# A change to a kernel

A Trainium2 kernel in Tile for eight cores. Each change is traced through the code before it is run; then its result is given, and at the end why.

## The inputs

From the reference program:

~~~python
D_MODEL = 2048
BATCH = 1
SEQ = 256
DEPTH = 1
GDN_HEADS = 8
GDN_DK = 128
GDN_DV = 128
GDN_CONV = 4
GDN_CHUNK = 64
FOX_HEADS = 8
FOX_DH = 128
FOX_BLOCK = 128
MEM_LEN = 256
MEM_HEADS = 4
MEM_DH = 256
D_FF = 4 * D_MODEL
N_BRANCH = 3
EPS = 1e-6
GDN_QK = GDN_HEADS * GDN_DK
GDN_V = GDN_HEADS * GDN_DV
GDN_QKV = 2 * GDN_QK + GDN_V
FOX_W = FOX_HEADS * FOX_DH
MEM_W = MEM_HEADS * MEM_DH
IN_SPLITS = (GDN_QKV, GDN_V, GDN_HEADS, GDN_HEADS, FOX_W, FOX_W, FOX_W, FOX_HEADS, MEM_W, N_BRANCH * D_MODEL)
D_IN = 2 * GDN_QK + 2 * GDN_V + 2 * GDN_HEADS + 3 * FOX_W + FOX_HEADS + MEM_W + N_BRANCH * D_MODEL
kernel_name = "hybrid_gdn_fox_memory_block"
_drawn_inputs = setup_float32
def setup_float32(seed: int = 0) -> dict:
    key = jax.random.key(0)
    ks = jax.random.split(key, 24)
    L, D = DEPTH, D_MODEL
    nrm = lambda k, shape, fan_in: jax.random.normal(k, shape, jnp.float32) * (fan_in ** -0.5)
    gain = lambda k, shape: 1.0 + 0.02 * jax.random.normal(k, shape, jnp.float32)
    a_log = jnp.log(jax.random.uniform(ks[5], (L, GDN_HEADS), jnp.float32, 1.0, 16.0))
    dt = jnp.exp(jax.random.uniform(ks[6], (L, GDN_HEADS), jnp.float32, np.log(1e-3), np.log(1e-1)))
    dt_bias = dt + jnp.log(-jnp.expm1(-dt))
    return {
        "x": jax.random.normal(ks[0], (BATCH, SEQ, D), jnp.float32),
        "mem": jax.random.normal(ks[1], (BATCH, MEM_LEN, D), jnp.float32),
        "g_mix": gain(ks[2], (L, D)),
        "w_in": nrm(ks[3], (L, D, D_IN), D),
        "conv_w": nrm(ks[4], (L, GDN_CONV, GDN_QKV), GDN_CONV),
        "a_log": a_log,
        "dt_bias": dt_bias,
        "gdn_norm_g": gain(ks[7], (L, GDN_DV)),
        "fox_b_f": jax.random.uniform(ks[8], (L, FOX_HEADS), jnp.float32, 1.0, 4.0),
        "fox_q_norm": gain(ks[9], (L, FOX_DH)),
        "fox_k_norm": gain(ks[10], (L, FOX_DH)),
        "g_mem": gain(ks[11], (L, D)),
        "w_mem_kv": nrm(ks[12], (L, D, 2 * MEM_W), D),
        "mem_q_norm": gain(ks[13], (L, MEM_DH)),
        "mem_k_norm": gain(ks[14], (L, MEM_DH)),
        "w_up_gdn": nrm(ks[15], (L, GDN_V, D), GDN_V),
        "w_up_fox": nrm(ks[16], (L, FOX_W, D), FOX_W),
        "w_up_mem": nrm(ks[17], (L, MEM_W, D), MEM_W),
        "w_out": nrm(ks[18], (L, D, D), D),
        "g_mlp": gain(ks[19], (L, D)),
        "w_ff1": nrm(ks[20], (L, D, D_FF), D),
        "w_ff2": nrm(ks[21], (L, D_FF, D), D_FF),
    }
def setup_float32(seed=0):
    import zlib
    import numpy as np
    out = dict(_drawn_inputs(seed))
    spreads = {}
    factors = {'g_mix': 4.197,
     'gdn_norm_g': 8.0,
     'fox_q_norm': 8.0,
     'fox_k_norm': 8.0,
     'g_mem': 8.0,
     'mem_q_norm': 8.0,
     'mem_k_norm': 8.0,
     'g_mlp': 3.354}
    for name, (base, spread) in spreads.items():
        noise = np.random.default_rng([zlib.crc32(name.encode()), seed]).standard_normal(out[name].shape)
        drawn = base * np.exp(spread * noise) if base else spread * noise
        out[name] = __import__('jax').numpy.asarray(drawn.astype(out[name].dtype))
    for name, factor in factors.items():
        out[name] = (out[name] * factor).astype(out[name].dtype)
    return out
def setup_inputs():
    return {k: jnp.asarray(v).astype(jnp.bfloat16) for k, v in setup_float32(0).items()}
~~~

## The kernel

This version passes the check below. Parts that the changes do not touch are left out, as marked.

~~~python
import numpy as np
import ml_dtypes
import concourse.bass as bass
from concourse import mybir
from concourse.replica_groups import get_hbm_peer
AF = mybir.ActivationFunctionType
ALU = mybir.AluOpType
AX = mybir.AxisListType
BF = mybir.dt.bfloat16
F32 = mybir.dt.float32
ALL = ("core_a", "core_b", "hbm")
EPS = 1e-6
def input_shard_spec():
    cols3 = (None, None, ALL)
    return {
        "g_mlp": (None, ALL),
        "a_log": (None, ALL), "dt_bias": (None, ALL), "fox_b_f": (None, ALL),
        "w_up_gdn": cols3, "w_up_fox": cols3, "w_up_mem": cols3,
        "w_out": cols3, "w_ff1": cols3,
        "w_ff2": (None, ALL, None),
    }
def _tables():
# ... lines 23 to 32 left out
    for l in range(7):
        w = 1 << l
        J, I = i[:, None], i[None, :]
        b[:, 3 + l] = (I // (2 * w) == J // (2 * w)) & ((I // w) % 2 == 1) & ((J // w) % 2 == 0)
    return f, b.astype(ml_dtypes.bfloat16)
def kernel(tc, ins, outs):
    nc = tc.nc
    V, S, G, T, D = nc.vector, nc.scalar, nc.gpsimd, nc.tensor, nc.sync
    out = outs[0]
    ftab_np, btab_np = _tables()
    ftab_d = nc.inline_tensor(ftab_np, name="ftab")
# ... lines 44 to 47 left out
    with tc.sbuf_pool(name="sb", bufs=1) as sb, tc.psum_pool(name="pb", bufs=3) as pb, \
            tc.psum_pool(name="pg", bufs=3) as pg, tc.psum_pool(name="po", bufs=2) as po:
        def st(shape, dt, name, **kw):
            return sb.tile(shape, dt, name=name, **kw)
        def big(name, shape=None, dt=F32):
            return pb.tile(shape or [128, 512], dt, name=name, tag="big")
        def chain(name, shape=None, dt=F32):
            return pg.tile(shape or [128, 512], dt, name=name, tag="chain")
        def small(name, shape=None, dt=F32):
            return po.tile(shape or [128, 512], dt, name=name, tag="small")
        loads = []
        def after(i, *prev):
            for p in prev:
                tc.add_manual_dep(i.ins, p.ins.name, dep_order, reason="order")
            return i
        win_n = [3]
        def row(*insts):
            for a, b in zip(insts, insts[1:]):
                after(b, a)
        def ld(out_, in_, hold=None):
            i = D.dma_start(out=out_, in_=in_).ins
            if hold is not None:
                tc.add_manual_dep(i, hold.ins.name, dep_sync, reason="hold")
            if loads:
                tc.add_manual_dep(i, loads[-1].name, dep_order, reason="load order")
            if len(loads) >= 5:
                tc.add_manual_dep(i, loads[-win_n[0]].name, dep_sync, reason="load window")
            loads.append(i)
        class Order:
            def __init__(self, eng):
                self.eng, self.last = eng, []
            def __getattr__(self, op):
                f = getattr(self.eng, op)
                def run(*a, **k):
                    i = after(f(*a, **k), *self.last)
                    self.last = [i]
                    return i
                return run
# ... lines 86 to 92 left out
        def rows_of(src, r0, n, c0, w):
            return src[bass.ds(r0, n), bass.ds(c0, w)].rearrange("(a p) f -> p a f", p=128)
        win, wkv = ins["w_in"][0], ins["w_mem_kv"][0]
        btab = st([128, 10, 128], BF, "btab")
        ftab = st([128, 4, 128], F32, "ftab")
        ident = btab[:, 0, :]
        rows = [st([8, 128], BF, f"rows{i}") for i in range(3)]
# ... lines 100 to 106 left out
        S.dma_start(out=btab[:, 0:1, :], in_=btab_d[:, 0:1, :])
# ... lines 108 to 112 left out
        G.dma_start(out=rows[0][:], in_=gm3[bass.ds(gmine, 1024)].rearrange("(a f) -> a f", f=128))
        G.dma_start(out=rows[2][:], in_=ins["g_mem"][0][bass.ds(gmine, 1024)].rearrange("(a f) -> a f", f=128))
        G.dma_start(out=rowc[:],
                    in_=ins["conv_w"][0].rearrange("k (s f) -> k s f", s=3)[:, :, bass.ds(pidg * 128, 128)])
        hot = st([128, 8], F32, "hot")
        G.dma_start(out=hot[:], in_=eye_d[bass.ds(pidg, 1), :].to_broadcast([128, 8]))
        G.dma_start(out=rowb[0:1, :], in_=ins["gdn_norm_g"][:, :])
        G.dma_start(out=rowb[1:2, :], in_=ins["fox_q_norm"][:, :])
        G.dma_start(out=rowb[2:3, :], in_=ins["fox_k_norm"][:, :])
        G.dma_start(out=rowb[3:5, :], in_=ins["mem_q_norm"][0].rearrange("(a f) -> a f", f=128))
        G.dma_start(out=rowb[5:7, :], in_=ins["mem_k_norm"][0].rearrange("(a f) -> a f", f=128))
        G.dma_start(out=rowb[7:9, :], in_=ins["g_mlp"][0].rearrange("(a f) -> a f", f=128))
        G.dma_start(out=rows[1][:], in_=gm3[bass.ds(gtheirs, 1024)].rearrange("(a f) -> a f", f=128))
        for tt in range(2):
# ... lines 127 to 132 left out
        ld(Wqkv[:, :, 2, :], rows_of(win, mine, 1024, hp + 2048, 256))
        ld(ftab[:], ftab_d[:, :, :])
        ld(btab[:, 1:, :], btab_d[:, 1:, :])
        win_n[0] = 2
        Wm = st([128, 8, 3, 256], BF, "Wm", tag="wm")
        ld(Wm[:, :, 0, :], rows_of(win, mine, 1024, hp + 7192, 256))
        mt = st([128, 2, 1024], BF, "mt", tag="mt")
        ld(mt[:], ins["mem"][0][:, bass.ds(mine, 1024)].rearrange("(t p) f -> p t f", p=128))
        ld(Wm[:, :, 1, :], rows_of(wkv, mine, 1024, hp, 256))
        ld(Wm[:, :, 2, :], rows_of(wkv, mine, 1024, hp + 1024, 256))
# ... lines 143 to 145 left out
        for tt in range(2):
# ... lines 147 to 155 left out
        def load_ff1(j, tag):
            t = st([128, 8, 1024], BF, f"W1{j}", tag=tag)
            for i in range(4):
                r0 = 1024 * j + 256 * i
                ld(t[:, 2 * i:2 * i + 2, :], ins["w_ff1"][0, r0:r0 + 256, :].rearrange("(a p) f -> p a f", p=128))
            return t
        OT = [None] + [st([128, 8, 256], BF, f"OT{b}", tag=f"ot{b}") for b in (1, 2)]
        OA = [st([128, 8, 128], BF, f"OA{h}", tag=f"oa{h}") for h in range(2)]
        scR = st([128, 50], F32, "scR")
        kR = st([128, 256], BF, "kR")
        qvR = st([128, 2, 256], BF, "qvR")
        mR = st([128, 1024], F32, "mR", tag="mR")
        mvR = st([128, 258], F32, "mvR")
        YT = st([128, 2, 8, 256], BF, "YT")
# ... lines 170 to 172 left out
        def collective(bufs, n):
            return tc.collective(replica_groups=[list(range(8))], shared_outs=[t[:] for t in bufs], sems=n)
        def gather(cc, sems, dst, src, a2a=False):
            sem = sems.pop(0)
            pat = dict(rearrange="R p S f -> S p R f") if a2a else dict(repeat="R p f -> S p R f")
            inc = cc.remote_dma_broadcast_einops(dst, src, remote_sem=sem, **pat)
            cc.wait_inc(sem, inc, acquire=[dst])
        sent = []
        def swap(cc, sems, pairs, ns=2500):
            use = [sems.pop(0) for _ in pairs]
            for arm in tc.SwitchCoreId([mybir.EngineType.Pool], n=128):
                p = get_hbm_peer(arm.pa)
                for sem, (dst, src) in zip(use, pairs):
                    sent[:] = [cc.remote_dma(dst, src, remote_sem=sem, pid=p.peer_pid, routing_id=p.peer_routing_id,
                                             dma_engine_mask=p.peer_dma_mask)]
            for sem, (dst, _) in zip(use, pairs):
                cc.wait_inc(sem, bin(p.peer_dma_mask).count("1"), acquire=[dst], expected_ns=ns)
        with collective([OT[1], OT[2], *OA, scR, kR, qvR, mR, mvR, zvR, fR, YT, X2], 16) as cc:
            sems = list(cc.sems)
            ones = st([128, 128], BF, "ones")
            V.memset(ones[:], 1.0)
            onesf = st([128, 128], F32, "onesf")
            V.memset(onesf[:], 1.0)
            cst = st([128, 8], F32, "cst")
            V.memset(cst[:, 0:4], -0.5)
            V.memset(cst[:, 4:8], 0.5)
            gx = st([128, 24], F32, "gx")
            warm = st([128, 512], BF, "warm", tag="ctv")
            V.memset(warm[:], 0.0)
            wp = small("wp")
            for _ in range(9):
                T.matmul(wp[:], lhsT=warm[:, 0:128], rhs=warm[:], start=True, stop=True)
            def gcols(src, dst, name):
                n = src.shape[0]
                ps = small("gp" + name, [128, n], BF)
                T.transpose(ps[:], src[:], btab[:n, 0, :n])
                V.tensor_copy(dst, ps[:])
            ev = [None, None, None]
            seq = []
            def transposed(src, dst, g0, name, first=(), dfirst=(), pool=chain, VE=V, SE=S):
                for i in range(2):
                    ps = pool(f"tp{name}{i}", [128, 4, 256], BF)
                    for kb in range(4):
                        for tt in range(2):
                            c = (4 * i + kb) * 128
                            ev[2] = after(T.transpose(ps[:, kb, tt * 128:tt * 128 + 128], src[:, tt, c:c + 128], ident), *first)
                    d = dst[:, 4 * i:4 * i + 4, :]
                    g = gx[:, g0 + 4 * i:g0 + 4 * i + 4]
                    for kb in range(4):
                        if i == 0:
                            ev[0] = after(VE.tensor_scalar(d[:, kb, :], ps[:, kb, :], g[:, kb:kb + 1], None, op0=ALU.mult), *dfirst)
                        else:
                            ev[1] = SE.activation(d[:, kb, :], ps[:, kb, :], AF.Copy, scale=g[:, kb:kb + 1])
            XT = st([128, 16, 256], BF, "XT", tag="xT")
            gcols(rows[0], gx[:, 0:8], "a")
            transposed(xt[0], XT[:, 0:8, :], 0, "x0")
            scS = st([128, 50], F32, "scS")
            junk = st([128, 1024], BF, "junk")
            jund = st([128, 1024], BF, "jund", tag="MT")
            after(S.activation(junk[:], xt[0][:, 0, :], AF.Square, accum_out=scS[:, 48:49]), ev[1])
            after(V.scalar_tensor_tensor(jund[:], xt[0][:, 1, :], 1.0, xt[0][:, 1, :], op0=ALU.mult, op1=ALU.mult,
                                         accum_out=scS[:, 49:50]), ev[0])
            pj = []
            def proj_t(j, off, ps):
                mms = [T.matmul(ps[:, :256], lhsT=Wqkv[:, kb, j, bass.ds(off, 128)], rhs=XT[:, kb, :],
                                start=kb == 0, stop=kb == 7) for kb in range(8)]
                if pj:
                    after(mms[0], *pj)
                pj[:] = [mms[-1]]
                return ps
            def add_t(ps, rec):
                return T.matmul(ps, lhsT=ident, rhs=rec, start=False, stop=True, skip_group_check=True)
            sc = small("sc", [128, 2, 24])
            for tt in range(2):
                for kb in range(8):
# ... lines 248 to 250 left out
            swap(cc, sems, [(scR[:], scS[:])])
            cw = small("cw", [128, 3, 4], BF)
            for j in range(3):
                T.transpose(cw[:, j, :], rowc[:, j, :], btab[:4, 0, :4])
            cwf = st([128, 12], BF, "cwf")
            V.tensor_copy(cwf[:], cw[:].rearrange("p a f -> p (a f)"))
            dw = st([128, 12, 128], BF, "dw")
            for j in (1, 0, 2):
                V.tensor_tensor(dw[:, 4 * j:4 * j + 4, :], btab[:, 0:1, :].to_broadcast([128, 4, 128]),
                                cwf[:, 4 * j:4 * j + 4].unsqueeze(2).to_broadcast([128, 4, 128]), op=ALU.mult)
            kS = st([128, 256], BF, "kS", tag="kS")
            S.copy(kS[:], proj_t(0, oth, chain("kP"))[:, :256])
            kps = proj_t(0, own, big("kps"))
            swap(cc, sems, [(kR[:], kS[:])])
            rst = st([128, 4], F32, "rst")
            V.tensor_tensor(rst[:, 0:2], scS[:, 48:50], scR[:, 48:50], op=ALU.add)
            V.tensor_scalar(rst[:, 0:2], rst[:, 0:2], 1.0 / 2048, EPS, op0=ALU.mult, op1=ALU.add)
            m2 = st([128, 4], F32, "m2")
            V.tensor_copy(m2[:, 0:2], rst[:, 0:2])
            em = st([128, 4], F32, "em")
            V.tensor_scalar(em[:, 0:2], m2[:, 0:2], EPS, None, op0=ALU.mult)
            S.activation(rst[:, 0:2], rst[:, 0:2], AF.Ln)
            rexp = S.activation(rst[:, 0:2], rst[:, 0:2], AF.Exp, scale=-0.5)
            rx, rm = rst[:, 0:2], rst[:, 2:4]
            qvS = st([128, 2, 256], BF, "qvS")
            after(S.copy(qvS[:, 0, :], proj_t(1, oth, chain("qP"))[:, :256]), rexp)
            swap(cc, sems, [(qvR[:, 0, :], qvS[:, 0, :])])
            qps = proj_t(1, own, big("qps"))
            vcp = S.copy(qvS[:, 1, :], proj_t(2, oth, chain("vP"))[:, :256])
            rbp = small("rbp", [128, 256])
            for tt in range(2):
                mm = T.matmul(rbp[:, tt * 128:tt * 128 + 128], lhsT=rst[:, tt:tt + 1].to_broadcast([128, 128]),
                              rhs=ftab[:, 0, :], start=True, stop=True)
                after(mm, *pj)
                pj[:] = [mm]
            ak = after(add_t(kps[:, :256], kR[:]), mm)
            pj[:] = [ak]
            vps = proj_t(2, own, big("vps"))
            vpl = pj[0]
            swap(cc, sems, [(qvR[:, 1, :], qvS[:, 1, :])])
            H = {}
            def conv_silu(ps, j, name):
                cp = st([128, 260], BF, "cp" + name)
                G.memset(cp[:, 0:3], 0.0)
                cpi = V.tensor_tensor(cp[:, 3:259], ps[:, :256], rbc[:], op=ALU.mult)
                c = (big if name == "v" else chain)("cv" + name)
                for i in range(4):
                    mm = T.matmul(c[:, :256], lhsT=dw[:, 4 * j + i, :], rhs=cp[:, i:i + 256], start=i == 0, stop=i == 3)
                    mm0 = mm if i == 0 else mm0
                t = st([128, 256], F32, "ct" + name, tag="ct" + name)
                ta = after(S.activation(t[:], c[:, :256], AF.Tanh, scale=0.5), bt)
                o = st([128, 256], BF, "cs" + name, tag="cs" + name)
                oi = V.scalar_tensor_tensor(o[:], t[:], 1.0, c[:, :256], op0=ALU.add, op1=ALU.mult)
                H[name] = (cpi, mm0, mm, ta, oi)
                return o
            rbc = st([128, 256], F32, "rbc")
            hbf = st([128, 3], F32, "hbf")
            V.tensor_copy(hbf[:], hb[:])
            hr = st([128, 2, 1], F32, "hr")
            V.tensor_scalar(hr[:, :, 0], rx, 0.5, None, op0=ALU.mult)
            s24 = st([128, 2, 3, 8], F32, "s24")
            V.tensor_tensor(s24[:].rearrange("p t c h -> p (t c h)"), scS[:, 0:48], scR[:, 0:48], op=ALU.add)
            V.tensor_tensor(s24[:].rearrange("p t c h -> p (t c) h"), s24[:].rearrange("p t c h -> p (t c) h"),
                            hot[:].unsqueeze(1).to_broadcast([128, 6, 8]), op=ALU.mult)
            s6 = st([128, 2, 3], F32, "s6")
            V.tensor_reduce(s6[:].rearrange("p t c -> p (t c)"), s24[:].rearrange("p t c h -> p (t c) h"), axis=AX.X, op=ALU.add)
            sv = st([128, 2, 3], F32, "sv")
            V.tensor_tensor(sv[:], s6[:], rx.unsqueeze(2).to_broadcast([128, 2, 3]), op=ALU.mult)
            beta = st([128, 2], F32, "beta")
            sp = st([128, 2, 2], F32, "sp")
            V.tensor_scalar(sp[:, :, 0], sv[:, :, 1], hbf[:, 1:2], None, op0=ALU.add)
            V.tensor_scalar(sp[:, :, 1], sv[:, :, 2], hbf[:, 2:3], -1.0, op0=ALU.add, op1=ALU.mult)
            ab = st([128, 2, 2], F32, "ab")
            abi = V.scalar_tensor_tensor(ab[:], sp[:], -1.0, sp[:], op0=ALU.mult, op1=ALU.max)
            after(V.tensor_copy(rbc[:], rbp[:]), abi)
            ea = st([128, 1], F32, "ea")
            S.activation(ea[:], hbf[:, 0:1], AF.Exp)
            S.activation(ab[:], ab[:], AF.Exp, scale=-1.0)
            lnv = S.activation(ab[:], ab[:], AF.Ln, bias=1.0)
            after(vcp, lnv)
            V.scalar_tensor_tensor(sp[:], sp[:], 0.0, ab[:], op0=ALU.max, op1=ALU.add)
            gd = st([128, 2], F32, "gd")
            gdi = V.tensor_scalar(gd[:], sp[:, :, 0], ea[:], -1.0, op0=ALU.mult, op1=ALU.mult)
            spf = sp[:, :, 1]
            bt = after(S.activation(beta[:], sv[:, :, 0], AF.Tanh, scale=0.5), lnv)
            bti = V.tensor_scalar(beta[:], beta[:], 0.5, 0.5, op0=ALU.mult, op1=ALU.add)
            k2 = conv_silu(kps, 1, "k")
            row(gdi, H["k"][0])
            Up = ftab[:, 1, :]
            gm = st([128, 2, 128], F32, "gm", tag="gm")
            for tt in range(2):
                gmi = after(V.tensor_scalar(gm[:, tt, :], ftab[:, 2, :], gd[:, tt:tt + 1], None, op0=ALU.mult), H["k"][0])
            aq = after(add_t(qps[:, :256], qvR[:, 0, :]), vpl, H["k"][2])
            dp = small("dp", [128, 3, 128])
            dp0 = after(T.matmul(dp[:, 0, :], lhsT=gm[:, 0, :], rhs=Up, start=True, stop=True))
            T.matmul(dp[:, 1, :], lhsT=gm[:, 1, :], rhs=Up, start=True, stop=True)
            T.matmul(dp[:, 2, :], lhsT=gm[:, 0, :], rhs=onesf[:], start=True, stop=False)
            dp3 = T.matmul(dp[:, 2, :], lhsT=gd[:, 1:2].to_broadcast([128, 128]), rhs=Up, start=False, stop=True)
            dte = st([128, 3, 128], F32, "dte")
            dtx = S.activation(dte[:], dp[:], AF.Exp)
            dts = st([128, 2, 128], F32, "dts")
            V.tensor_tensor(dts[:], dte[:, 0:2, :], btab[:, 1:2, :].to_broadcast([128, 2, 128]), op=ALU.mult)
            V.tensor_tensor(dte[:, 0:2, :], dte[:, 0:2, :], btab[:, 2:3, :].to_broadcast([128, 2, 128]), op=ALU.mult)
            mvS = st([128, 258], F32, "mvS")
            q2 = conv_silu(qps, 0, "q")
            row(H["k"][4], H["q"][0])
            row(gmi, bti, H["k"][4])
            nq = st([128, 4], F32, "nq")
            r2b = st([128, 2], F32, "r2b")
            eq = st([128, 2], F32, "eq")
            prods, sqi = [], []
            for idx, a in ((0, k2), (2, q2)):
                sq = st([128, 256], BF, f"sq{idx}", tag=f"sq{idx}")
                sqi.append(S.activation(sq[:], a[:], AF.Square))
                nqk = small(f"nqk{idx}", [128, 2])
                for tt in range(2):
                    T.matmul(nqk[:, tt:tt + 1], lhsT=sq[:, tt * 128:tt * 128 + 128], rhs=ones[:, 0:1], start=True, stop=True)
                V.tensor_scalar(nq[:, idx:idx + 2], nqk[:], 4 * EPS, None, op0=ALU.add)
                if idx == 0:
                    V.reciprocal(r2b[:], nq[:, 0:2])
                    V.tensor_tensor(r2b[:], r2b[:], beta[:], op=ALU.mult)
                else:
                    V.tensor_scalar(eq[:], nq[:, 2:4], 128.0 * EPS, None, op0=ALU.mult)
                ps = chain(f"kk{idx}", [128, 3, 128])
                after(T.matmul(ps[:, 0, :], lhsT=k2[:, 0:128], rhs=a[:, 0:128], start=True, stop=True))
                T.matmul(ps[:, 1, :], lhsT=k2[:, 128:256], rhs=a[:, 128:256], start=True, stop=True)
                kl = T.matmul(ps[:, 2, :], lhsT=k2[:, 0:128], rhs=a[:, 128:256], start=True, stop=True)
                prods.append(ps)
                if idx == 0:
                    row(sqi[0], dtx)
                    seq[:] = [H["q"][2]]
                    MT = st([128, 8, 256], BF, "MT", tag="MT")
                    gcols(rows[2], gx[:, 16:24], "m")
                    transposed(mt, MT[:], 16, "m")
            kk, kq = prods
            CT = [st([128, 128], BF, f"CT{tt}") for tt in range(2)]
            for tt in range(2):
                cti = V.scalar_tensor_tensor(CT[tt][:], kk[:, tt, :], r2b[:, tt:tt + 1], dts[:, tt, :], op0=ALU.mult, op1=ALU.mult)
            BT = st([128, 128], BF, "BT")
            PT = st([128, 3, 128], BF, "PT")
            V.scalar_tensor_tensor(BT[:], kk[:, 2, :], r2b[:, 0:1], dte[:, 2, :], op0=ALU.mult, op1=ALU.mult)
            for tt in range(2):
                V.scalar_tensor_tensor(PT[:, tt, :], kq[:, tt, :], r2b[:, tt:tt + 1], dte[:, tt, :], op0=ALU.mult, op1=ALU.mult)
            V.scalar_tensor_tensor(PT[:, 2, :], kq[:, 2, :], r2b[:, 0:1], dte[:, 2, :], op0=ALU.mult, op1=ALU.mult)
            mS = st([128, 1024], F32, "mS", tag="xt0")
            def proj_n(act, rhs, n, tt, ps, chained=True, first=True):
                for kb in range(8):
                    mm = T.matmul(ps[:, :n], lhsT=act[:, kb, tt * 128:tt * 128 + 128], rhs=rhs(kb), start=kb == 0 and first, stop=kb == 7,
                                  skip_group_check=not first)
                    if kb == 0 and seq:
                        after(mm, seq[0])
                if chained:
                    seq[:] = [mm]
                return ps
            def mem_qk(w, act):
                ps = big(f"mqk{w}")
                for tt in range(2):
                    proj_n(act, lambda kb: Wm[:, kb, w, :], 256, tt, ps[:, tt * 256:tt * 256 + 256])
                d = mS[:, 512 * w:512 * w + 512]
                S.copy(d[:, 0:256], ps[:, 0:256])
                V.tensor_copy(d[:, 256:512], ps[:, 256:512])
            mem_qk(0, XT)
            Cm = [[None, None] for _ in range(7)]
            for l in range(7):
                for tt in range(2):
                    m = st([128, 128], BF, f"Cm{l}{tt}")
                    (V if l < 3 else G).tensor_tensor(m[:], CT[tt][:], btab[:, 3 + l, :], op=ALU.mult)
                    Cm[l][tt] = m
            TA = [None, None]
            for tt in range(2):
                u0 = chain(f"u0{tt}", [128, 128], BF)
                T.transpose(u0[:], Cm[0][tt][:], ident)
                TA[tt] = st([128, 2, 128], BF, f"TA{tt}")
                V.tensor_tensor(TA[tt][:, 0, :], ident, u0[:], op=ALU.subtract)
                V.tensor_tensor(TA[tt][:, 1, :], ident, Cm[0][tt][:], op=ALU.subtract)
            for l in range(1, 7):
                for tt in range(2):
                    t = TA[tt]
                    ps = chain(f"lv{l}{tt}", [128, 3, 128])
                    T.matmul(ps[:, 2, :], lhsT=Cm[l][tt][:], rhs=t[:, 0, :], start=True, stop=True)
                    U = st([128, 128], BF, f"U{l}{tt}", tag=f"U{tt}", bufs=2)
                    S.copy(U[:], ps[:, 2, :])
                    if l < 6:
                        T.matmul(ps[:, 0, :], lhsT=t[:, 1, :], rhs=U[:], start=True, stop=True)
                    T.matmul(ps[:, 1, :], lhsT=U[:], rhs=t[:, 1, :], start=True, stop=True)
                    n = st([128, 2, 128], BF, f"TN{l}{tt}", tag=f"TN{tt}", bufs=2)
                    lo = 0 if l < 6 else 1
                    V.tensor_tensor(n[:, lo:, :], t[:, lo:, :], ps[:, lo:2, :], op=ALU.subtract)
                    TA[tt] = n
            add_t(vps[:, :256], qvR[:, 1, :])
            v2 = conv_silu(vps, 2, "v")
            rinv = st([128, 2], F32, "rinv")
            G.tensor_scalar(rinv[:], nq[:, 0:2], 0.25, None, op0=ALU.mult)
            G.tensor_tensor(rinv[:], rinv[:], cst[:, 4:6], op=ALU.pow)
            vtp = small("vtp", [128, 2, 128], BF)
            for tt in range(2):
                T.transpose(vtp[:, tt, :], v2[:, tt * 128:tt * 128 + 128], ident)
            Vr = st([128, 2, 128], BF, "Vr")
            for tt in range(2):
                V.tensor_scalar(Vr[:, tt, :], vtp[:, tt, :], rinv[:, tt:tt + 1], None, op0=ALU.mult)
            Z = st([128, 2, 128], BF, "Z")
            z0 = chain("z0", [128, 128])
            T.matmul(z0[:], lhsT=TA[0][:, 1, :], rhs=Vr[:, 0, :], start=True, stop=True)
            V.tensor_copy(Z[:, 0, :], z0[:])
            bz = chain("bz", [128, 128])
            T.matmul(bz[:], lhsT=BT[:], rhs=Z[:, 0, :], start=True, stop=True)
            R1 = st([128, 128], BF, "R1")
            V.tensor_tensor(R1[:], Vr[:, 1, :], bz[:], op=ALU.subtract)
            z1 = chain("z1", [128, 128])
            T.matmul(z1[:], lhsT=TA[1][:, 1, :], rhs=R1[:], start=True, stop=True)
            V.tensor_copy(Z[:, 1, :], z1[:])
            gc = st([128, 9], F32, "gc")
            gcols(rowb, gc[:], "r")
            gqk = st([128, 1], F32, "gqk")
            V.tensor_scalar(gqk[:], gc[:, 1:2], gc[:, 2:3], 128.0 ** -0.5, op0=ALU.mult, op1=ALU.mult)
            gmm = st([128, 2], F32, "gmm")
            V.tensor_tensor(gmm[:], gc[:, 3:5], gc[:, 5:7], op=ALU.mult)
            V.tensor_scalar(gmm[:], gmm[:], 256.0 ** -0.5, None, op0=ALU.mult)
            mem_qk(1, MT)
            after(S.activation(junk[:], mt[:, 0, :], AF.Square, accum_out=mvS[:, 256:257]), sqi[1])
            jum = st([128, 1024], BF, "jum", tag="wo")
            after(V.scalar_tensor_tensor(jum[:], mt[:, 1, :], 1.0, mt[:, 1, :], op0=ALU.mult, op1=ALU.mult, accum_out=mvS[:, 257:258]), cti)
            ps = big("mvP")
            for tt in range(2):
                proj_n(MT, lambda kb: Wm[:, kb, 2, bass.ds(oth, 128)], 128, tt, ps[:, tt * 128:tt * 128 + 128])
            S.copy(mvS[:, 0:256], ps[:, 0:256])
            ps = big("mvO")
            for tt in range(2):
                proj_n(MT, lambda kb: Wm[:, kb, 2, bass.ds(own, 128)], 128, tt, ps[:, tt * 128:tt * 128 + 128])
            mvo = st([128, 256], F32, "mvo")
            V.tensor_copy(mvo[:], ps[:, 0:256])
            swap(cc, sems, [(mR[:], mS[:]), (mvR[:], mvS[:])])
            fp = small("fp", [128, 3, 128])
            T.matmul(fp[:, 0, :], lhsT=spf[:, 0:1].to_broadcast([128, 128]), rhs=Up, start=True, stop=True)
            T.matmul(fp[:, 2, :], lhsT=spf[:, 0:1].to_broadcast([128, 128]), rhs=onesf[:], start=True, stop=False)
            T.matmul(fp[:, 2, :], lhsT=spf[:, 1:2].to_broadcast([128, 128]), rhs=Up, start=False, stop=True)
            fb = st([128, 3, 128], F32, "fb")
            V.tensor_tensor(fb[:, 0, :], fp[:, 0, :], ftab[:, 3, :], op=ALU.add)
            V.tensor_copy(fb[:, 1, :], fp[:, 0, :])
            V.tensor_tensor(fb[:, 2, :], fp[:, 2, :], ftab[:, 3, :], op=ALU.add)
            zvS = st([128, 2, 256], BF, "zvS")
            fS = st([128, 2, 256], F32, "fS", tag="mt")
            def pe(i):
                after(i, *seq)
                seq[:] = [i]
            def TM(*a, **k):
                pe(T.matmul(*a, **k))
            def TT(*a):
                pe(T.transpose(*a))
            def pool(i):
                after(i, *sent)
                sent[:] = [i]
            for js, dst, rec in ((0, fS, fR), (2, zvS, zvR)):
                ps = big(f"pP{js}")
# ... lines 505 to 508 left out
                swap(cc, sems, [(rec[:], dst[:])])
            fO, zO = chain("fO"), chain("zO")
            for js, ps in ((0, fO), (2, zO)):
                for tt in range(2):
                    proj_n(XT, lambda kb: Wz[:, kb, js:js + 2, bass.ds(own, 128)], 256, tt, ps[:, tt * 256:tt * 256 + 256], first=tt == 0)
            VV, SS = Order(V), Order(S)
            def softmax(lgs, name):
                out_, sms = [], []
                for i, lg in enumerate(lgs):
                    n = lg.shape[-1]
                    mx = st([128, 1], F32, f"mx{name}{i}")
                    VV.tensor_reduce(mx[:], lg, axis=AX.X, op=ALU.max, negate=True)
                    e = st([128, n], F32, f"e{name}{i}", tag="ef1" if name == "f" else f"em{i}", bufs=1)
                    sm = st([128, 1], F32, f"sm{name}{i}")
                    SS.activation(e[:], lg, AF.Exp, bias=mx[:], accum_out=sm[:])
                    sms.append((e, sm))
                    if name == "f":
                        finish(sms.pop(), f"{name}{i}", out_)
                for i, x in enumerate(sms):
                    finish(x, f"{name}{i}", out_)
                return out_
            def finish(x, name, out_):
                e, sm = x
                VV.reciprocal(sm[:], sm[:])
                p = st([128, e.shape[-1]], BF, "p" + name)
                SS.activation(p[:], e[:], AF.Copy, scale=sm[:])
                out_.append(p)
            gt, gps = {}, {}
            def gate(b, cb, lo=0, hi=16):
                if lo == 0:
                    gps[b, cb] = big(f"g{b}{cb}")
                for kb in range(lo, hi):
                    TM(gps[b, cb][:, :256], lhsT=Wg[b][:, kb, cb * 128:cb * 128 + 128], rhs=XT[:, kb, :], start=kb == 0, stop=kb == 15)
            def gate_out(b, cb):
                p = st([128, 256], F32, f"gp{b}{cb}", tag=("ctk", "ctq")[cb])
                VV.tensor_tensor(p[:], gps[b, cb][:, :256], rbc[:], op=ALU.mult)
                t = st([128, 256], BF, f"gt{b}{cb}")
                SS.activation(t[:], p[:], AF.Tanh, scale=0.5)
                gt[b, cb] = t
            ost = st([128, 2], F32, "ost")
            orr = st([128, 2], F32, "orr")
            oas = []
            def delta_stat(tt):
                oa = chain(f"oa{tt}", [128, 128])
                if tt == 0:
                    TM(oa[:], lhsT=PT[:, 0, :], rhs=Z[:, 0, :], start=True, stop=True)
                else:
                    TM(oa[:], lhsT=PT[:, 2, :], rhs=Z[:, 0, :], start=True, stop=False)
                    TM(oa[:], lhsT=PT[:, 1, :], rhs=Z[:, 1, :], start=False, stop=True)
                oas.append(oa)
                c = slice(tt, tt + 1)
                SS.activation(junk[:, :128], oa[:], AF.Square, accum_out=ost[:, c])
                VV.scalar_tensor_tensor(ost[:, c], ost[:, c], 1.0 / 128, eq[:, c], op0=ALU.mult, op1=ALU.add)
                pool(G.tensor_tensor(orr[:, c], ost[:, c], cst[:, 0:1], op=ALU.pow))
            mst = st([128, 4], F32, "mst")
            mraw = mS[:, 0:1024].rearrange("p (a f) -> p a f", a=4)
            VV.tensor_tensor(m2[:, 2:4], mvS[:, 256:258], mvR[:, 256:258], op=ALU.add)
            VV.tensor_scalar(m2[:, 2:4], m2[:, 2:4], 1.0 / 2048, EPS, op0=ALU.mult, op1=ALU.add)
            VV.tensor_scalar(em[:, 2:4], m2[:, 2:4], EPS, None, op0=ALU.mult)
            for w in (1, 0):
                d = slice(512 * w, 512 * w + 512)
                VV.tensor_tensor(mraw[:, 2 * w:2 * w + 2, :].rearrange("p a f -> p (a f)"), mS[:, d], mR[:, d], op=ALU.add)
                for tt in range(2):
                    SS.activation(junk[:, :256], mraw[:, 2 * w + tt, :], AF.Square, accum_out=mst[:, 2 * w + tt:2 * w + tt + 1])
            mr = st([128, 4], F32, "mr")
            VV.scalar_tensor_tensor(mr[:], mst[:], 1.0 / 256, em[:], op0=ALU.mult, op1=ALU.add)
            pool(G.tensor_tensor(mr[:], mr[:], cst[:, 0:4], op=ALU.pow))
            fst = st([128, 2, 2], F32, "fst")
            fraw = []
            for tt in range(2):
                f = st([128, 256], F32, f"fqk{tt}")
                VV.tensor_tensor(f[:], fO[:, tt * 256:tt * 256 + 256], fR[:, tt, :], op=ALU.add)
                fraw.append(f)
                for j in range(2):
                    SS.activation(junk[:, :128], f[:, 128 * j:128 * j + 128], AF.Square, accum_out=fst[:, tt, j:j + 1])
            fr = st([128, 2, 2], F32, "fr")
            VV.scalar_tensor_tensor(fr[:], fst[:], 1.0 / 128, em[:, 0:2].unsqueeze(2).to_broadcast([128, 2, 2]),
                                    op0=ALU.mult, op1=ALU.add)
            pool(G.tensor_tensor(fr[:].rearrange("p a b -> p (a b)"), fr[:].rearrange("p a b -> p (a b)"), cst[:, 0:4], op=ALU.pow))
            mns = []
            for i in range(4):
                n = st([128, 256], BF, f"mn{i}")
                VV.tensor_scalar(n[:], mraw[:, i, :], mr[:, i:i + 1], None, op0=ALU.mult)
                mns.append(n)
            gcols(rows[1], gx[:, 8:16], "b")
            transposed(xt[1], XT[:, 8:16, :], 8, "x1", seq, pool=big, VE=VV, SE=SS)
            seq[:] = [ev[2]]
            mT = []
            for w in range(2):
                tp = small(f"mtp{w}", [128, 2, 256], BF)
                for tt in range(2):
                    for h in range(2):
                        TT(tp[:, h, tt * 128:tt * 128 + 128], mns[2 * w + tt][:, h * 128:h * 128 + 128], ident)
                t = st([128, 2, 256], BF, f"mT{w}")
                if w == 0:
                    for h in range(2):
                        VV.tensor_scalar(t[:, h, :], tp[:, h, :], gmm[:, h:h + 1], None, op0=ALU.mult)
                else:
                    SS.copy(t[:], tp[:])
                mT.append(t)
            for tt in range(2):
                pe(add_t(zO[:, tt * 256:tt * 256 + 256], zvR[:, tt, :]))
            delta_stat(0)
            delta_stat(1)
# ... lines 613 to 615 left out
            for tt in range(2):
                fn = st([128, 2, 128], BF, f"fn{tt}")
                for j in range(2):
                    SS.activation(fn[:, j, :], fraw[tt][:, 128 * j:128 * j + 128], AF.Copy, scale=fr[:, tt, j:j + 1])
                fns.append(fn)
            lps = []
            for tt in range(2):
                lp = small(f"mlp{tt}", [128, 256])
                for h in range(2):
                    TM(lp[:], lhsT=mT[0][:, h, tt * 128:tt * 128 + 128], rhs=mT[1][:, h, :], start=h == 0, stop=h == 1)
                lps.append(lp[:])
            zs, Vf, ogs = [], [], []
            for tt in range(2):
# ... lines 629 to 781 left out
        PR = st([128, 4096], BF, "PR", tag="wo")
        FO = [st([128, 8, n], BF, f"FO{i}", tag=t) for i, (t, n) in enumerate((("ot1", 128), ("MT", 128), ("ot2", 128), ("xt1", 64), ("zvR", 64)))]
        with collective([SQr, PR, *FO], 12) as cc:
# ... lines 785 to 796 left out
            HT = [st([128, 8, 128], BF, f"HT{h}", tag=f"oa{h}") for h in range(2)]
# ... lines 798 to 811 left out
            VO = Order(V)
# ... lines 813 to 816 left out
            def ff2(n):
                h, c, w = groups[n]
                pbf = st([128, 8, w], BF, f"pbf{n}", tag=("xt0", "mR")[n % 2])
                pbs.append(pbf)
                for i in range(2):
                    ps = big(f"f2{n}{i}")
                    for j in range(8):
                        rhs = W2[j // 2][:, j % 2, :].rearrange("p (s f) -> p s f", s=8)[:, 4 * i:4 * i + 4, c:c + w]
                        T.matmul(ps[:, 0:4 * w], lhsT=HT[h][:, j, :], rhs=rhs, start=j == 0, stop=j == 7)
                    d = pbf[:, 4 * i:4 * i + 4, :].rearrange("p a f -> p (a f)")
                    S.copy(d, ps[:, 0:4 * w])
            def exchange(n):
                gather(cc, sems, parts[n], pbs[n][:], a2a=True)
            def reduce(n):
                h, c, w = groups[n]
                s = st([128, w], F32, f"sm{n}", tag="sm", bufs=2)
                VO.tensor_reduce(s[:], parts[n].rearrange("p r f -> p f r"), axis=AX.X, op=ALU.add)
                VO.scalar_tensor_tensor(fin[h][:, c:c + w], s[:], rr2[:, h:h + 1], x2n[:, h, c:c + w],
                                        op0=ALU.mult, op1=ALU.add)
            spans = [(0, 0, 128), (0, 128, 128), (1, 0, 128), (1, 128, 64), (1, 192, 64)]
            def store(k):
                h, lo, w = spans[k]
                gather(cc, sems, FO[k][:], fin[h][:, lo:lo + w])
                D.dma_start(out=orows[h, :, :, lo:lo + w], in_=FO[k][:])
# ... lines 841 to 864 left out
~~~

## The check

Each version is built for the chip and then run in the instruction-level simulator with its race detector on. The run must end, and the outputs must be finite and agree with the reference within bounds. A version can fail by a data race, a semaphore race, a deadlock, NaN or inf, wrong values, a read of memory that it has not written, or a refusal by the build. The simulator fills memory that was never written with NaN and refuses most reads of bytes that still belong to an earlier tile. Tile gives a tile its slot at its first write; tiles of one tag take their slots in the order in which the code first writes them, while other ready work may be reordered; a deadlock over slots is found when the kernel is built.

## Change 1, to the kernel above

~~~diff
--- before.py
+++ after.py
@@ -288,21 +288,19 @@
             vps = proj_t(2, own, big("vps"))
             vpl = pj[0]
             swap(cc, sems, [(qvR[:, 1, :], qvS[:, 1, :])])
-            H = {}
-            def conv_silu(ps, j, name):
+            def conv_in(ps, name):
                 cp = st([128, 260], BF, "cp" + name)
                 G.memset(cp[:, 0:3], 0.0)
-                cpi = V.tensor_tensor(cp[:, 3:259], ps[:, :256], rbc[:], op=ALU.mult)
+                return cp, V.tensor_tensor(cp[:, 3:259], ps[:, :256], rbc[:], op=ALU.mult)
+            def conv_mm(cp, j, name):
                 c = (big if name == "v" else chain)("cv" + name)
-                for i in range(4):
-                    mm = T.matmul(c[:, :256], lhsT=dw[:, 4 * j + i, :], rhs=cp[:, i:i + 256], start=i == 0, stop=i == 3)
-                    mm0 = mm if i == 0 else mm0
+                return c, [T.matmul(c[:, :256], lhsT=dw[:, 4 * j + i, :], rhs=cp[:, i:i + 256], start=i == 0, stop=i == 3)
+                           for i in range(4)]
+            def silu2(c, name):
                 t = st([128, 256], F32, "ct" + name, tag="ct" + name)
-                ta = after(S.activation(t[:], c[:, :256], AF.Tanh, scale=0.5), bt)
+                ta = S.activation(t[:], c[:, :256], AF.Tanh, scale=0.5)
                 o = st([128, 256], BF, "cs" + name, tag="cs" + name)
-                oi = V.scalar_tensor_tensor(o[:], t[:], 1.0, c[:, :256], op0=ALU.add, op1=ALU.mult)
-                H[name] = (cpi, mm0, mm, ta, oi)
-                return o
+                return o, ta, V.scalar_tensor_tensor(o[:], t[:], 1.0, c[:, :256], op0=ALU.add, op1=ALU.mult)
             rbc = st([128, 256], F32, "rbc")
             hbf = st([128, 3], F32, "hbf")
             V.tensor_copy(hbf[:], hb[:])
@@ -333,62 +331,70 @@
             gdi = V.tensor_scalar(gd[:], sp[:, :, 0], ea[:], -1.0, op0=ALU.mult, op1=ALU.mult)
             spf = sp[:, :, 1]
             bt = after(S.activation(beta[:], sv[:, :, 0], AF.Tanh, scale=0.5), lnv)
-            bti = V.tensor_scalar(beta[:], beta[:], 0.5, 0.5, op0=ALU.mult, op1=ALU.add)
-            k2 = conv_silu(kps, 1, "k")
-            row(gdi, H["k"][0])
+            cpk, cpki = conv_in(kps, "k")
+            cvk, ckm = conv_mm(cpk, 1, "k")
+            row(vpl, ckm[0])
             Up = ftab[:, 1, :]
             gm = st([128, 2, 128], F32, "gm", tag="gm")
-            for tt in range(2):
-                gmi = after(V.tensor_scalar(gm[:, tt, :], ftab[:, 2, :], gd[:, tt:tt + 1], None, op0=ALU.mult), H["k"][0])
-            aq = after(add_t(qps[:, :256], qvR[:, 0, :]), vpl, H["k"][2])
+            gmi = [V.tensor_scalar(gm[:, tt, :], ftab[:, 2, :], gd[:, tt:tt + 1], None, op0=ALU.mult) for tt in range(2)]
+            bti = V.tensor_scalar(beta[:], beta[:], 0.5, 0.5, op0=ALU.mult, op1=ALU.add)
+            row(gdi, cpki, *gmi, bti)
+            k2, tak, oki = silu2(cvk, "k")
+            row(bt, tak)
+            row(bti, oki)
             dp = small("dp", [128, 3, 128])
-            dp0 = after(T.matmul(dp[:, 0, :], lhsT=gm[:, 0, :], rhs=Up, start=True, stop=True))
-            T.matmul(dp[:, 1, :], lhsT=gm[:, 1, :], rhs=Up, start=True, stop=True)
-            T.matmul(dp[:, 2, :], lhsT=gm[:, 0, :], rhs=onesf[:], start=True, stop=False)
-            dp3 = T.matmul(dp[:, 2, :], lhsT=gd[:, 1:2].to_broadcast([128, 128]), rhs=Up, start=False, stop=True)
+            dpm = [T.matmul(dp[:, 0, :], lhsT=gm[:, 0, :], rhs=Up, start=True, stop=True),
+                   T.matmul(dp[:, 1, :], lhsT=gm[:, 1, :], rhs=Up, start=True, stop=True),
+                   T.matmul(dp[:, 2, :], lhsT=gm[:, 0, :], rhs=onesf[:], start=True, stop=False),
+                   T.matmul(dp[:, 2, :], lhsT=gd[:, 1:2].to_broadcast([128, 128]), rhs=Up, start=False, stop=True)]
+            row(ckm[-1], *dpm)
+            mvS = st([128, 258], F32, "mvS")
+            nq = st([128, 4], F32, "nq")
+            r2b = st([128, 2], F32, "r2b")
+            eq = st([128, 2], F32, "eq")
+            def products(idx, a):
+                ps = chain(f"kk{idx}", [128, 3, 128])
+                return ps, [T.matmul(ps[:, 0, :], lhsT=k2[:, 0:128], rhs=a[:, 0:128], start=True, stop=True),
+                            T.matmul(ps[:, 1, :], lhsT=k2[:, 128:256], rhs=a[:, 128:256], start=True, stop=True),
+                            T.matmul(ps[:, 2, :], lhsT=k2[:, 0:128], rhs=a[:, 128:256], start=True, stop=True)]
+            def norms(idx, a):
+                sq = st([128, 256], BF, f"sq{idx}", tag=f"sq{idx}")
+                sqi = S.activation(sq[:], a[:], AF.Square)
+                nqk = small(f"nqk{idx}", [128, 2])
+                mm = [T.matmul(nqk[:, tt:tt + 1], lhsT=sq[:, tt * 128:tt * 128 + 128], rhs=ones[:, 0:1], start=True, stop=True)
+                      for tt in range(2)]
+                return sqi, mm, V.tensor_scalar(nq[:, idx:idx + 2], nqk[:], 4 * EPS, None, op0=ALU.add)
+            kk, kkm = products(0, k2)
+            sqk, nkm, nki = norms(0, k2)
+            V.reciprocal(r2b[:], nq[:, 0:2])
+            V.tensor_tensor(r2b[:], r2b[:], beta[:], op=ALU.mult)
+            row(dpm[-1], *kkm, *nkm)
             dte = st([128, 3, 128], F32, "dte")
             dtx = S.activation(dte[:], dp[:], AF.Exp)
+            row(tak, sqk, dtx)
             dts = st([128, 2, 128], F32, "dts")
             V.tensor_tensor(dts[:], dte[:, 0:2, :], btab[:, 1:2, :].to_broadcast([128, 2, 128]), op=ALU.mult)
             V.tensor_tensor(dte[:, 0:2, :], dte[:, 0:2, :], btab[:, 2:3, :].to_broadcast([128, 2, 128]), op=ALU.mult)
-            mvS = st([128, 258], F32, "mvS")
-            q2 = conv_silu(qps, 0, "q")
-            row(H["k"][4], H["q"][0])
-            row(gmi, bti, H["k"][4])
-            nq = st([128, 4], F32, "nq")
-            r2b = st([128, 2], F32, "r2b")
-            eq = st([128, 2], F32, "eq")
-            prods, sqi = [], []
-            for idx, a in ((0, k2), (2, q2)):
-                sq = st([128, 256], BF, f"sq{idx}", tag=f"sq{idx}")
-                sqi.append(S.activation(sq[:], a[:], AF.Square))
-                nqk = small(f"nqk{idx}", [128, 2])
-                for tt in range(2):
-                    T.matmul(nqk[:, tt:tt + 1], lhsT=sq[:, tt * 128:tt * 128 + 128], rhs=ones[:, 0:1], start=True, stop=True)
-                V.tensor_scalar(nq[:, idx:idx + 2], nqk[:], 4 * EPS, None, op0=ALU.add)
-                if idx == 0:
-                    V.reciprocal(r2b[:], nq[:, 0:2])
-                    V.tensor_tensor(r2b[:], r2b[:], beta[:], op=ALU.mult)
-                else:
-                    V.tensor_scalar(eq[:], nq[:, 2:4], 128.0 * EPS, None, op0=ALU.mult)
-                ps = chain(f"kk{idx}", [128, 3, 128])
-                after(T.matmul(ps[:, 0, :], lhsT=k2[:, 0:128], rhs=a[:, 0:128], start=True, stop=True))
-                T.matmul(ps[:, 1, :], lhsT=k2[:, 128:256], rhs=a[:, 128:256], start=True, stop=True)
-                kl = T.matmul(ps[:, 2, :], lhsT=k2[:, 0:128], rhs=a[:, 128:256], start=True, stop=True)
-                prods.append(ps)
-                if idx == 0:
-                    row(sqi[0], dtx)
-                    seq[:] = [H["q"][2]]
-                    MT = st([128, 8, 256], BF, "MT", tag="MT")
-                    gcols(rows[2], gx[:, 16:24], "m")
-                    transposed(mt, MT[:], 16, "m")
-            kk, kq = prods
+            aq = after(add_t(qps[:, :256], qvR[:, 0, :]), nkm[-1])
+            cpq, cpqi = conv_in(qps, "q")
+            row(oki, cpqi)
+            cvq, cqm = conv_mm(cpq, 0, "q")
+            seq[:] = [aq]
             CT = [st([128, 128], BF, f"CT{tt}") for tt in range(2)]
             for tt in range(2):
                 cti = V.scalar_tensor_tensor(CT[tt][:], kk[:, tt, :], r2b[:, tt:tt + 1], dts[:, tt, :], op0=ALU.mult, op1=ALU.mult)
+            q2, taq, oqi = silu2(cvq, "q")
+            row(dtx, taq)
+            row(cti, oqi)
+            MT = st([128, 8, 256], BF, "MT", tag="MT")
+            gcols(rows[2], gx[:, 16:24], "m")
+            transposed(mt, MT[:], 16, "m", [cqm[-1]], [cti])
+            sqq, nqm, nqi = norms(2, q2)
+            V.tensor_scalar(eq[:], nq[:, 2:4], 128.0 * EPS, None, op0=ALU.mult)
             BT = st([128, 128], BF, "BT")
             PT = st([128, 3, 128], BF, "PT")
             V.scalar_tensor_tensor(BT[:], kk[:, 2, :], r2b[:, 0:1], dte[:, 2, :], op0=ALU.mult, op1=ALU.mult)
+            kq, kqm = products(2, q2)
             for tt in range(2):
                 V.scalar_tensor_tensor(PT[:, tt, :], kq[:, tt, :], r2b[:, tt:tt + 1], dte[:, tt, :], op0=ALU.mult, op1=ALU.mult)
             V.scalar_tensor_tensor(PT[:, 2, :], kq[:, 2, :], r2b[:, 0:1], dte[:, 2, :], op0=ALU.mult, op1=ALU.mult)
@@ -438,9 +444,9 @@
                     V.tensor_tensor(n[:, lo:, :], t[:, lo:, :], ps[:, lo:2, :], op=ALU.subtract)
                     TA[tt] = n
             add_t(vps[:, :256], qvR[:, 1, :])
-            v2 = conv_silu(vps, 2, "v")
+            v2 = silu2(conv_mm(conv_in(vps, "v")[0], 2, "v")[0], "v")[0]
             rinv = st([128, 2], F32, "rinv")
-            G.tensor_scalar(rinv[:], nq[:, 0:2], 0.25, None, op0=ALU.mult)
+            after(G.tensor_scalar(rinv[:], nq[:, 0:2], 0.25, None, op0=ALU.mult), *sent)
             G.tensor_tensor(rinv[:], rinv[:], cst[:, 4:6], op=ALU.pow)
             vtp = small("vtp", [128, 2, 128], BF)
             for tt in range(2):
@@ -467,7 +473,7 @@
             V.tensor_tensor(gmm[:], gc[:, 3:5], gc[:, 5:7], op=ALU.mult)
             V.tensor_scalar(gmm[:], gmm[:], 256.0 ** -0.5, None, op0=ALU.mult)
             mem_qk(1, MT)
-            after(S.activation(junk[:], mt[:, 0, :], AF.Square, accum_out=mvS[:, 256:257]), sqi[1])
+            after(S.activation(junk[:], mt[:, 0, :], AF.Square, accum_out=mvS[:, 256:257]), sqq)
             jum = st([128, 1024], BF, "jum", tag="wo")
             after(V.scalar_tensor_tensor(jum[:], mt[:, 1, :], 1.0, mt[:, 1, :], op0=ALU.mult, op1=ALU.mult, accum_out=mvS[:, 257:258]), cti)
             ps = big("mvP")
~~~

### Trace

**Step 1, the hunks in order.**
- Hunk 1 splits `conv_silu` into `conv_in` (SBUF `cp`, Pool memset and Vector multiply), `conv_mm` (PSUM tag `chain`, or `big` for v) and `silu2` (SBUF `ct*`, `cs*`). The dictionary `H` goes.
- Hunk 2 re-emits the k convolution, `gm`, `bti`, `dp`, `products`, `norms`, `dte`, the q convolution, CT, MT, BT, kq and PT in a new order, with `row(...)` edges. PSUM tags: `chain` (3 slots), `small` (2), `big` (3).
- Hunk 3 rebuilds `v2` from the three helpers and orders the first Pool op of `rinv` behind `sent`.
- Hunk 4 replaces `sqi[1]` by `sqq`.
- No semaphore, remote buffer or shape changes.

**Step 2, names.** `cvk`, `ckm`, `cpk`, `cpki` come from `conv_in(kps, "k")` and `conv_mm(cpk, 1, "k")`. `k2` is bound by `silu2(cvk, "k")` before `products` is called. `rbc` is tiled and copied from `rbp` ahead of the first `conv_in`. `mvS`, `nq`, `r2b`, `eq` are tiled before use. `kk`, `kq`, `cti`, `sqq` are bound for CT, PT, `jum` and the junk activation. No printed line still reads `H`, `prods`, `sqi`, `dp3` or `kl`. `gmi` is now a list and is used only as `*gmi`. Names resolve wherever they are printed; some later ranges are left out.

**Step 3, do the order edges form a cycle?** Tensor: `vpl` → `ckm[0]`, `ckm[-1]` → dpm 0..3 → kkm 0..2 → nkm 0..1 → `aq`; `cqm[-1]` → MT transposes; `aq` → first `mem_qk(0)` matmul through `seq`.
Vector: `gdi` → `cpki` → gmi 0,1 → `bti` → `oki` → `cpqi`; `cti` → `oqi` and the first-half MT copies.
Scalar: `lnv` → `bt` → `tak` → `sqk` → `dtx` → `taq`.
Data edges across engines: `cpki` → ckm → `tak` → `oki` → kkm and `sqk` → nkm; gmi → dpm → `dtx`; `aq` → `cpqi` → cqm → `taq` → `oqi`. `bti` reads what `bt` wrote, and `bt` needs only `sv` and `lnv`. Every new edge goes from an earlier emitted instruction to a later one, within one engine. `vps`, whose last matmul is `vpl`, follows `ak`, which needs kR and not the convolution. The only backward edge is the old `after(vcp, lnv)`, and `lnv` depends on the scR exchange, not on `vcp`. The graph is acyclic before slots.

**Step 4, do the `chain` slots close a cycle?** First writes in code order: kP, qP, vP, cvk, kk0, cvq, tpm0, tpm1, kk2, u00.
- cvk, kk0, cvq take the slots of kP, qP, vP. Their readers are Scalar copies; the last, `vcp`, needs `lnv`, long satisfied.
- tpm0 needs cvk's slot: freed by `tak` and `oki`, both ahead of `cqm[-1]` in the dependencies.
- tpm1 needs kk0, cvq or tpm0 released. kk0 is released by the CTs and by `V.scalar_tensor_tensor(BT[:], kk[:, 2, :], ...)`. BT is emitted after `transposed(mt, ...)`; does it need anything from MT? Its inputs are kk0, r2b and dte, and no manual edge ties it to MT. cvq is released by `oqi`, which needs `cti` and `taq` only.
- kk2 needs `q2` and a third slot: cvq's after `oqi`, kk0's after BT, or tpm0's after the Vector copies, which need `cti` and `gx[:, 16:24]`.
- u00 follows with whichever of tpm0, tpm1, kk2 ends first; PT frees kk2.

Even strict rotation gives tpm1 ← BT and kk2 ← `oqi`, neither of which waits on the tile it admits. A Vector queue that held tpm0's copies before BT would also advance, because tpm0 already has its slot.

**Step 5, `small` and `big`.** Order in `small`: cw, rbp, dp, nqk0, gpm, nqk2, vtp, unchanged. dp takes cw's slot and nqk0 takes rbp's, freed by `V.tensor_copy(rbc[:], rbp[:])`. gpm needs dp released by `dtx`, which follows `sqk`, or nqk0 read by its `tensor_scalar`; `sqk` needs `k2`, not gpm. nqk2 needs one of dp, nqk0 and gpm released. The new chain dpm → kkm → nkm waits on no later small tile. In `big`, mqk0 needs kps, freed by `cpki`; cvv needs one of qps, mqk0 or vps, freed by `cpqi`, the copies or v's `conv_in`. `mem_qk(0)` now starts behind `aq` instead of the q convolution, and `aq` does not need it. These tags advance too.

**Step 6, PSUM accumulation.** The Trainium skill's PSUM page says a `first_mm` matmul clears the written bits of its whole bank in the quadrants it writes, so a start inside another open group would destroy a sum. In the dp bank, `dpm[2]` opens columns 256..383 with `start=True, stop=False` and `dpm[3]` adds. Could `dpm[0]` or `dpm[1]` land between them? `row(ckm[-1], *dpm)` fixes 0, 1, 2, 3, and matmuls complete in program order on that engine. The edge from `ckm[-1]` is tighter than the removed code.
kk0 and nqk hold only single-matmul groups: a later clear removes bits, not data. `aq` adds to qps with `start=False`; no other matmul starts in that bank while qps lives, so the bits set by the projection remain. Its removed waits were `vpl` and the k convolution; both precede `nkm[-1]` through the chain. cvq's four matmuls form one group in its own tile.

**Step 7, data order in SBUF.** `dts` reads dte[:, 0:2, :] before the in-place multiply overwrites it, in code order, so Tile tracks that hazard. BT and `PT[:, 2, :]` use dte[:, 2, :], which is not modified. r2b = 1/nq[:, 0:2] times beta: is beta already the 0.5, 0.5 form? `bti` is emitted before `norms(0, k2)` and the multiply, so the read tracks it. norms(2) writes nq[:, 2:4], eq reads exactly these columns, and rinv reads 0:2. MT shares its tag with `jund`, first written far earlier with no later reader. The conv padding `cp[:, 0:3]` is still memset and 3:259 written; the windows i..i+255 end at 258. Every read byte is written.

**Step 8, the removed `bt` wait for v and the `sent` edge.** `silu2` for v lacks `after(..., bt)`, which was only a schedule preference, as v's Tanh reads only `cvv`. On Pool, `sent` holds the remote transfer of the vcp exchange from `swap(cc, sems, [(qvR[:, 1, :], ...)])`, the same kind of object that `pool()` passes to `after` later. That transfer waits on `vcp`, never on rinv. Could it hold v itself? `add_t(vps[:, :256], qvR[:, 1, :])` needs the peer's transfer, and each peer's send is upstream of its own rinv. No cross-core cycle.

**Step 9, operands.** Pool touches `cp`, rinv and Cm only, all SBUF. Each Vector op still has at most one PSUM tensor: `o` combines SBUF `t` with `c`, CT combines kk with dts. Shapes are as before, and no SBUF tile is added.

**Step 10, weighing.** No fault was found. The riskiest new access is tpm1's first write in `chain`, behind kk0, whose last reader BT is emitted after it; the BT line closes it, since its inputs kk, r2b and dte owe nothing to MT. What remains is the builder's slot scheduling and the left-out lines. The forecast is a pass.

Verdict before the run: it passes the check (chance of passing: 87 in 100).

### Result

The version passed the check.

## Why change 1 passed

A near version deadlocked:

~~~text
concourse.bass_interp.DeadlockException: Deadlock detected!
Tile Wut_2201 (needed by I-2202, InstDMACopy from kernel.py::68) is waiting for a slot of tag 'wm' of pool 'sb' (bufs=1); all of that tag's slots are held by Wm_150.
If the tiles on a line above must be live at the same time, raise bufs= for their tag or give some of them another tag.
Core 0, ins I-924, InstMatmult from kernel.py::298 deadlocked waiting for instruction I-946, InstMatmult from kernel.py::377 to start in instruction I-924
Core 0, ins I-925, InstMatmult from kernel.py::298 deadlocked waiting for instruction I-924, InstMatmult from kernel.py::298 to start in instruction I-925
[cut]
~~~

From that version to this one (the hunks that bear on the fault; 3 others are left out):

~~~diff
--- before.py
+++ after.py
@@ -334,61 +332,68 @@
             spf = sp[:, :, 1]
             bt = after(S.activation(beta[:], sv[:, :, 0], AF.Tanh, scale=0.5), lnv)
-            bti = V.tensor_scalar(beta[:], beta[:], 0.5, 0.5, op0=ALU.mult, op1=ALU.add)
-            k2 = conv_silu(kps, 1, "k")
-            row(gdi, H["k"][0])
+            cpk, cpki = conv_in(kps, "k")
+            cvk, ckm = conv_mm(cpk, 1, "k")
+            row(vpl, ckm[0])
             Up = ftab[:, 1, :]
             gm = st([128, 2, 128], F32, "gm", tag="gm")
-            for tt in range(2):
-                gmi = after(V.tensor_scalar(gm[:, tt, :], ftab[:, 2, :], gd[:, tt:tt + 1], None, op0=ALU.mult), H["k"][0])
-            aq = after(add_t(qps[:, :256], qvR[:, 0, :]), vpl, H["k"][2])
+            gmi = [V.tensor_scalar(gm[:, tt, :], ftab[:, 2, :], gd[:, tt:tt + 1], None, op0=ALU.mult) for tt in range(2)]
+            bti = V.tensor_scalar(beta[:], beta[:], 0.5, 0.5, op0=ALU.mult, op1=ALU.add)
+            row(gdi, cpki, *gmi, bti)
+            k2, tak, oki = silu2(cvk, "k")
+            row(bt, tak)
+            row(bti, oki)
             dp = small("dp", [128, 3, 128])
-            dp0 = after(T.matmul(dp[:, 0, :], lhsT=gm[:, 0, :], rhs=Up, start=True, stop=True))
-            T.matmul(dp[:, 1, :], lhsT=gm[:, 1, :], rhs=Up, start=True, stop=True)
-            T.matmul(dp[:, 2, :], lhsT=gm[:, 0, :], rhs=onesf[:], start=True, stop=False)
-            dp3 = T.matmul(dp[:, 2, :], lhsT=gd[:, 1:2].to_broadcast([128, 128]), rhs=Up, start=False, stop=True)
+            dpm = [T.matmul(dp[:, 0, :], lhsT=gm[:, 0, :], rhs=Up, start=True, stop=True),
+                   T.matmul(dp[:, 1, :], lhsT=gm[:, 1, :], rhs=Up, start=True, stop=True),
+                   T.matmul(dp[:, 2, :], lhsT=gm[:, 0, :], rhs=onesf[:], start=True, stop=False),
+                   T.matmul(dp[:, 2, :], lhsT=gd[:, 1:2].to_broadcast([128, 128]), rhs=Up, start=False, stop=True)]
+            row(ckm[-1], *dpm)
+            mvS = st([128, 258], F32, "mvS")
+            nq = st([128, 4], F32, "nq")
+            r2b = st([128, 2], F32, "r2b")
+            eq = st([128, 2], F32, "eq")
+            def products(idx, a):
+                ps = chain(f"kk{idx}", [128, 3, 128])
+                return ps, [T.matmul(ps[:, 0, :], lhsT=k2[:, 0:128], rhs=a[:, 0:128], start=True, stop=True),
+                            T.matmul(ps[:, 1, :], lhsT=k2[:, 128:256], rhs=a[:, 128:256], start=True, stop=True),
+                            T.matmul(ps[:, 2, :], lhsT=k2[:, 0:128], rhs=a[:, 128:256], start=True, stop=True)]
+            def norms(idx, a):
+                sq = st([128, 256], BF, f"sq{idx}", tag=f"sq{idx}")
+                sqi = S.activation(sq[:], a[:], AF.Square)
+                nqk = small(f"nqk{idx}", [128, 2])
+                mm = [T.matmul(nqk[:, tt:tt + 1], lhsT=sq[:, tt * 128:tt * 128 + 128], rhs=ones[:, 0:1], start=True, stop=True)
+                      for tt in range(2)]
+                return sqi, mm, V.tensor_scalar(nq[:, idx:idx + 2], nqk[:], 4 * EPS, None, op0=ALU.add)
+            kk, kkm = products(0, k2)
+            sqk, nkm, nki = norms(0, k2)
+            V.reciprocal(r2b[:], nq[:, 0:2])
+            V.tensor_tensor(r2b[:], r2b[:], beta[:], op=ALU.mult)
+            row(dpm[-1], *kkm, *nkm)
             dte = st([128, 3, 128], F32, "dte")
             dtx = S.activation(dte[:], dp[:], AF.Exp)
+            row(tak, sqk, dtx)
             dts = st([128, 2, 128], F32, "dts")
             V.tensor_tensor(dts[:], dte[:, 0:2, :], btab[:, 1:2, :].to_broadcast([128, 2, 128]), op=ALU.mult)
             V.tensor_tensor(dte[:, 0:2, :], dte[:, 0:2, :], btab[:, 2:3, :].to_broadcast([128, 2, 128]), op=ALU.mult)
-            mvS = st([128, 258], F32, "mvS")
-            q2 = conv_silu(qps, 0, "q")
-            row(H["k"][4], H["q"][0])
-            row(gmi, bti, H["k"][4])
-            nq = st([128, 4], F32, "nq")
-            r2b = st([128, 2], F32, "r2b")
-            eq = st([128, 2], F32, "eq")
-            prods, sqi = [], []
-            for idx, a in ((0, k2), (2, q2)):
-                sq = st([128, 256], BF, f"sq{idx}", tag=f"sq{idx}")
-                sqi.append(S.activation(sq[:], a[:], AF.Square))
-                nqk = small(f"nqk{idx}", [128, 2])
-                for tt in range(2):
-                    T.matmul(nqk[:, tt:tt + 1], lhsT=sq[:, tt * 128:tt * 128 + 128], rhs=ones[:, 0:1], start=True, stop=True)
-                V.tensor_scalar(nq[:, idx:idx + 2], nqk[:], 4 * EPS, None, op0=ALU.add)
-                if idx == 0:
-                    V.reciprocal(r2b[:], nq[:, 0:2])
-                    V.tensor_tensor(r2b[:], r2b[:], beta[:], op=ALU.mult)
-                else:
-                    V.tensor_scalar(eq[:], nq[:, 2:4], 128.0 * EPS, None, op0=ALU.mult)
-                ps = chain(f"kk{idx}", [128, 3, 128])
-                after(T.matmul(ps[:, 0, :], lhsT=k2[:, 0:128], rhs=a[:, 0:128], start=True, stop=True))
-                T.matmul(ps[:, 1, :], lhsT=k2[:, 128:256], rhs=a[:, 128:256], start=True, stop=True)
-                kl = T.matmul(ps[:, 2, :], lhsT=k2[:, 0:128], rhs=a[:, 128:256], start=True, stop=True)
-                prods.append(ps)
-                if idx == 0:
-                    row(kl, H["q"][1])
-                    row(sqi[0], dtx)
-                    seq[:] = [H["q"][2]]
-                    MT = st([128, 8, 256], BF, "MT", tag="MT")
-                    gcols(rows[2], gx[:, 16:24], "m")
-                    transposed(mt, MT[:], 16, "m")
-            kk, kq = prods
+            aq = after(add_t(qps[:, :256], qvR[:, 0, :]), nkm[-1])
+            cpq, cpqi = conv_in(qps, "q")
+            row(oki, cpqi)
+            cvq, cqm = conv_mm(cpq, 0, "q")
+            seq[:] = [aq]
             CT = [st([128, 128], BF, f"CT{tt}") for tt in range(2)]
             for tt in range(2):
                 cti = V.scalar_tensor_tensor(CT[tt][:], kk[:, tt, :], r2b[:, tt:tt + 1], dts[:, tt, :], op0=ALU.mult, op1=ALU.mult)
+            q2, taq, oqi = silu2(cvq, "q")
+            row(dtx, taq)
+            row(cti, oqi)
+            MT = st([128, 8, 256], BF, "MT", tag="MT")
+            gcols(rows[2], gx[:, 16:24], "m")
+            transposed(mt, MT[:], 16, "m", [cqm[-1]], [cti])
+            sqq, nqm, nqi = norms(2, q2)
+            V.tensor_scalar(eq[:], nq[:, 2:4], 128.0 * EPS, None, op0=ALU.mult)
             BT = st([128, 128], BF, "BT")
             PT = st([128, 3, 128], BF, "PT")
             V.scalar_tensor_tensor(BT[:], kk[:, 2, :], r2b[:, 0:1], dte[:, 2, :], op0=ALU.mult, op1=ALU.mult)
+            kq, kqm = products(2, q2)
             for tt in range(2):
                 V.scalar_tensor_tensor(PT[:, tt, :], kq[:, tt, :], r2b[:, tt:tt + 1], dte[:, tt, :], op0=ALU.mult, op1=ALU.mult)
~~~

The place most easily broken is tag `chain` where the q convolution meets the k products. The near version emitted `q2 = conv_silu(qps, 0, "q")` first, then kk0's matmuls, and added `row(kl, H["q"][1])`. That makes the first matmul of cvq wait for the last kk0 product, which is emitted later. Tiles of one tag are first written in code order, so kk0 could not be written before cvq, and cvq waited for kk0. This is a cycle even though three slots exist.

The message agrees: I-924, a matmul from kernel.py::298, waits for I-946, from kernel.py::377, to start. Counted from the hunk headers, line 298 is the matmul in `conv_silu` and line 377 is `kl`, and `row(kl, H["q"][1])` is the edge that makes cvq's first matmul wait for it. The other half of the cycle, kk0 behind cvq, is not in the printed lines of the message and rests on the Tile rule. The `wm` line is likely a victim: the projections that read Wm never finish.

This version reaches the same engine order by emission. `kk, kkm = products(0, k2)` precedes `cvq, cqm = conv_mm(cpq, 0, "q")`, and `row(dpm[-1], *kkm, *nkm)` with `aq = after(..., nkm[-1])` points forward. The kernel before the change also emitted cvq first, but had no `row(kl, ...)`, which protected it.

The deciding rule, first writes of a tag in code order, is the stated Tile rule, not a skill page.

On a chip. No chip run of this version is shown, and a pass in the simulator leaves that open.

The trace in hindsight. The forecast was right. Steps 3 and 4 decided it: every new manual edge points forward in emission order, and `chain` is first written cvk, kk0, cvq, so kk0 never waits for cvq. Recounting the edges and the slot rotation confirms both.

Step 9 is false in "Pool touches `cp`, rinv and Cm only": Pool also reads `nq[:, 0:2]`, `cst[:, 4:6]`, `CT[tt][:]` and `btab`, all SBUF, so its conclusion stands. Step 2 is false in saying that no printed line still reads `sqi`: `norms` binds a local `sqi` and returns it. The name is bound there, so step 2's conclusion stands.

The doubt left in step 10, the builder's slot scheduling and the left-out lines, is settled by the pass for this build only. Step 2 left names in the omitted ranges open, and the pass settles them too.

To carry over. When a change reorders work with manual order edges, check each edge that makes an earlier-emitted instruction wait for a later one: if the earlier one makes the first write of a tile and the later one writes another tile of the same tag, first written later in the code, move the emission instead, because the tag's first-write order already runs the other way.
